# Gated linear-attention mixer followed by a squared-ReLU MLP

A Trainium2 kernel in Tile, and a series of changes to it. Each change is traced through the code, then its result is given.

The kernel runs one layer over 2048 tokens in four blocks of 512: GLA units 0 and 1 and HGRN units 2 and 3 build chunked linear attention, `out_proj` mixes the heads, and `residual` adds the input. For the projections and the MLP, fp32 operands are split into a high and a low part, and three matmuls per product accumulate in PSUM. The MLP forms seven products per grain in `up` and seven in `down`, whose sums are kept in twenty `acc` tiles. Decay, score and output work runs as Python generators that are advanced one segment at a time, and Tile derives waits and slot reuse from the traced order of writes and reads. A second layer object with `exact` set computes decays over several levels without the clamp to `LIMIT`.

## The inputs

The reference program's inputs, by name, type and shape:

~~~text
x: float32 [1, 2048, 1024]
w_in: float32 [1, 1024, 3600]
w_gk_up: float32 [1, 16, 256]
b_gk: float32 [1, 256]
gla_norm_w: float32 [1, 512]
hgrn_norm_w: float32 [1, 512]
hgrn_lower_bounds: float32 [2, 512]
w_out: float32 [1, 1024, 1024]
pre_mix_norm: float32 [1, 1024]
post_mix_norm: float32 [1, 1024]
pre_mlp_norm: float32 [1, 1024]
post_mlp_norm: float32 [1, 1024]
w_up: float32 [1, 1024, 4096]
w_down: float32 [1, 4096, 1024]
~~~

## The kernel

This version passes the check below. Parts that the changes do not touch are left out, as marked.

~~~python
from contextlib import ExitStack
import numpy as np
import concourse.bass as bass
from concourse import mybir
F32 = mybir.dt.float32
F32R = mybir.dt.float32r
I32 = mybir.dt.int32
AF = mybir.ActivationFunctionType
ALU = mybir.AluOpType
AX = mybir.AxisListType
PSUM = bass.MemoryType.PSUM
DRAM = bass.MemoryType.DRAM
P = 128
T = 2048
D = 1024
KT = D // P
FF = 4096
TB = 512
NBLK = T // TB
NCH = TB // P
TM = 1024
GF = 2
NG = FF // P // GF
WM = 528
WS = 576
PIECES = 72
NFLAG = P * (2 * NCH + 1)
EPS = 1e-6
LIMIT = 64.0
LEVELS = (64, 32, 16, 8, 4, 2, 1, 0)
GLA_SCALE = 1.0 / 16.0
GQ, GK, GV, GG, GLR, HQ, HF, HI, HG = 0, 256, 512, 1024, 1536, 1552, 2064, 2576, 3088
UNITS = (0, 2, 3, 1)
def pieces():
    out = []
    def chan(*cols):
        out.extend(("chan", half * 512, [(col, P)]) for half in range(2) for col in cols)
# ... lines 38 to 50 left out
class Weights:
    LIVE = 12
    RAW = 4
    LATE = 12
    def __init__(self, layer, store):
        self.layer, self.plan, self.raw, self.parts = layer, [], {}, {}
        self.store = store
        self.loaded = self.split = self.taken = self.freed = 0
    def add(self, n, chan=False, eng="vector"):
        self.plan.append((n, chan, eng))
    def part(self):
        y = self.layer
        return y.wp.tile([P, 2, WS], F32R, tag="w", name=y.name("w"), bufs=self.LIVE)
    def give(self, z):
        n, chan, _ = self.plan[self.split]
        hi, lo = z[:, 0, :n], z[:, 1, :n]
        if chan:
            hi, lo = (x.rearrange("p (k n) -> p k n", n=P) for x in (hi, lo))
        self.parts[self.split] = (hi, lo)
        self.split += 1
    def load(self):
        y = self.layer
        while self.loaded < len(self.plan):
            i = self.loaded
            n = self.plan[i][0]
            if i < PIECES + self.LATE:
                if i >= self.split + self.RAW:
                    return
                raw = y.wp.tile([P, WM], F32, tag="wr", name=y.name("wr"), bufs=self.RAW)[:, :n]
                (y.nc.scalar if i < self.RAW else y.nc.sync).dma_start(raw, y.io["w_mix"][i % PIECES, :, :n])
                self.raw[i] = raw
            else:
                if self.split < i or i >= self.freed + self.LIVE:
                    return
                z = self.part()
                y.nc.sync.dma_start(z[:, :, :n].bitcast(F32), self.store[i % PIECES, :, :, :n])
                self.give(z)
            self.loaded += 1
# ... lines 89 to 99 left out
    def pump(self, n):
        self.load()
        while n and self.split < PIECES + self.LATE and self.split - self.freed < self.LIVE:
            self.prep()
            n -= 1
    def take(self):
        if self.split == self.taken:
            assert self.split - self.freed < self.LIVE
            self.prep()
        self.taken += 1
        return self.parts.pop(self.taken - 1)
    def free(self, n=1):
        self.freed += n
class Layer:
    SLOTS = {"wide": 8, "ct": 15}
    def __init__(self, tc, io, consts, exact):
        self.tc, self.nc, self.io, self.c, self.exact = tc, tc.nc, io, consts, exact
        self.tag = "x" if exact else "f"
        self.n = 0
        self.load = [0.0, 0.0]
        self.share = 0.5
        self.tasks = []
        self.hold = False
        self.rs, self.hn, self.vdone, self.vg = {}, {}, {}, {}
    def run(self, wsplit, h2d, hcd, ud):
        tc = self.tc
        self.wsplit, self.h2d, self.hcd, self.ud = wsplit, h2d, hcd, ud
        with tc.tile_pool(name=f"ac{self.tag}", bufs=1, reuse_waits="tile") as self.ac:
# ... lines 128 to 130 left out
            with ExitStack() as late:
                with ExitStack() as ctx:
                    self.sb = ctx.enter_context(tc.tile_pool(name=f"sb{self.tag}", bufs=1))
                    self.ps = ctx.enter_context(tc.tile_pool(name=f"ps{self.tag}", bufs=1, space=PSUM))
                    with ExitStack() as early:
                        self.wp = early.enter_context(tc.tile_pool(name=f"wp{self.tag}", bufs=1, side="right"))
                        self.pz = early.enter_context(
                            tc.tile_pool(name=f"pz{self.tag}", bufs=1, space=PSUM, side="right"))
# ... lines 139 to 159 left out
    def name(self, s):
        self.n += 1
        return f"{s}_{self.tag}{self.n}"
    def t(self, shape, tag, dt=F32, bufs=None):
        n = self.SLOTS[tag] if bufs is None else bufs
        if self.exact and tag == "ct":
            n -= 1
        return self.sb.tile(shape, dt, tag=tag, name=self.name(tag), bufs=n)
    def ct(self, dt=F32):
        return self.t([P, TB], "ct", dt)
    def along(self):
        return self.ac.tile([P, 2 * TB], F32R, tag="act", name=self.name("act"), bufs=16)
    def stage(self):
        return self.ac.tile([P, D], F32, tag="st", name=self.name("st"), bufs=3)
    def aslots(self):
        z = self.along()
        return z[:, :TB], z[:, TB:]
    def zp(self):
        return self.pz.tile([P, TB], F32, tag="zp", name=self.name("zp"), bufs=4)
    def at(self):
        return self.ps.tile([P, TB], F32, tag="at", name=self.name("at"), bufs=4)
    def small(self, key, shape, dt=F32):
        return self.sb.tile(list(shape), dt, name=self.name(key), bufs=1)
    def after(self, x, y):
        self.nc.vector.tensor_copy(x[:, :1], y)
    def load_const(self, key):
        if not self.exact:
            self.nc.sync.dma_start(self.c[key], self.io[key])
    def static(self, key, shape):
        tl = self.small(key, shape)
        self.nc.sync.dma_start(tl, self.io[key])
        return tl
    def spawn(self, task):
        self.tasks.append(task)
        return task
    def step(self):
        if not self.exact:
            self.tasks = [t for t in self.tasks if next(t, self) is not self]
        elif not self.hold:
            self.drain()
    def drain(self, *tasks):
# ... lines 201 to 208 left out
        self.tasks = [t for t in self.tasks if t not in tasks] if tasks else []
    def split(self, hi, lo, raw, gain=None, eng=None):
        nc = self.nc
        eng = nc.vector if eng is None else eng
        if gain is None:
            nc.scalar.activation(hi, raw, AF.Copy)
            eng.tensor_sub(lo, raw, hi.bitcast(F32))
        else:
            nc.scalar.activation(hi, raw, AF.Copy, scale=gain)
            nc.vector.scalar_tensor_tensor(lo, raw, gain, hi.bitcast(F32), ALU.mult, ALU.subtract)
        return hi, lo
    def mm3(self, out, a, b, i, n):
        mm = self.nc.tensor.matmul
        mm(out, a[0], b[0], start=i == 0, stop=False)
        mm(out, a[0], b[1], start=False, stop=False)
        mm(out, a[1], b[0], start=False, stop=i == n - 1)
    def rstd(self, ss, width, n):
        nc = self.nc
        ms = self.t([P, n], "ms", bufs=4)
        nc.vector.tensor_scalar(ms, ss, 1.0 / width, EPS, ALU.mult, ALU.add)
        r = self.t([P, n], "rs", bufs=8)
        nc.gpsimd.tensor_tensor(r, ms, self.c["neghalf"][:, :n], ALU.pow)
        return r
    def sigmoid(self, out, z):
        nc = self.nc
        nc.scalar.activation(out, z, AF.Abs)
        nc.scalar.activation(out, out, AF.Exp, scale=-1.0)
        nc.scalar.activation(out, out, AF.Ln, bias=1.0)
        nc.vector.scalar_tensor_tensor(out, z, 0.0, out, ALU.min, ALU.subtract)
        nc.scalar.activation(out, out, AF.Exp)
    def plan(self):
        self.w = Weights(self, self.wsplit)
        for b in range(NBLK):
            for i, (kind, u, cols) in enumerate(pieces()):
                n = sum(n for _, n in cols) * (4 if kind == "chan" else 1)
                self.w.add(n, kind == "chan", "vector" if i < Weights.LATE and i % 2 and kind == "value" else "gpsimd")
    def mixer(self):
        for tag, n, width in (("wr", Weights.RAW, WM), ("w", Weights.LIVE, 2 * WS), ("pad", 1, 48)):
            self.wp.tile([P, width], F32R if tag == "w" else F32, tag=tag, name=self.name(tag), bufs=n)
        self.first_input()
        for b in range(NBLK):
            self.b, self.oT, self.g = b, {}, {}
            if b == NBLK - 1:
                self.pre_mlp = self.small("pre_mlp", [P, KT])
                self.nc.sync.dma_start(self.pre_mlp, self.io["pre_mlp_norm"])
                def halves():
                    wide = [self.t([P, D], "wide") for _ in range(2)]
                    return [w[:, h * 512:h * 512 + 512] for w in wide for h in range(2)]
                self.spawn(self.combine(0, halves))
            for u in UNITS:
                if u == 3 and b + 1 < NBLK:
                    self.spawn(self.stats(b + 1))
                self.hold = True
                self.unit(u)
                self.hold = False
                self.step()
            self.out_proj(b)
    def first_input(self):
        self.w.load()
        self.xs = [self.input_tile(0, 0), self.input_tile(0, 1)]
        self.pre_mix = self.static("pre_mix_norm", [P, KT])
        self.xs += [self.input_tile(0, k) for k in range(2, KT)]
        self.hn[0] = [self.split(*self.aslots(), x, self.pre_mix[:, k:k + 1]) for k, x in enumerate(self.xs)]
    def normalised(self, early):
        nc = self.nc
        self.load_const("ident")
        for _ in range(3):
            yield
        rs = self.norms(0)
        for x in early:
            nc.vector.tensor_mul(x, x, rs)
        yield
        hn = []
        for k, x in enumerate(self.xs):
            nc.vector.scalar_tensor_tensor(x, x, self.pre_mix[:, k:k + 1], rs, ALU.mult, ALU.mult)
            hn.append(self.split(*self.aslots(), x))
            yield
        self.xs = hn
    def setup_mixer(self):
        nc = self.nc
        self.load_const("cmask")
        self.normw = self.static("norm_w", [P, 8])
        self.b_gk = self.static("b_gk", [P, 2])
        wgk = self.ct()[:16, :256]
        nc.sync.dma_start(wgk, self.io["w_gk_up"])
        self.wgk = self.split(self.small("wgk", (16, 256), F32R), self.small("wgk", (16, 256), F32R), wgk)
        lbr = self.static("hgrn_lower_bounds", [P, 4, 2])
        mx, den, self.lb, self.oml = (self.small(x, (P, 4)) for x in ("lbm", "lbd", "lb", "oml"))
        e = self.small("lbe", (P, 4, 2))
        nc.vector.tensor_max(mx, lbr[:, :, 0], lbr[:, :, 1])
        for r in range(2):
            nc.vector.tensor_sub(e[:, :, r], lbr[:, :, r], mx)
        nc.scalar.activation(e, e, AF.Exp)
        nc.vector.tensor_add(den, e[:, :, 0], e[:, :, 1])
        nc.vector.reciprocal(den, den)
        nc.vector.tensor_mul(self.lb, e[:, :, 0], den)
        nc.vector.tensor_scalar(self.oml, self.lb, -1.0, 1.0, ALU.mult, ALU.add)
        self.S, self.PT, self.npt = [], [], 0
        for i in range(6):
            self.S.append(self.small("S", (P, P)))
            nc.vector.memset(self.S[-1], 0.0)
        for i in range(2 if self.exact else 3):
            self.PT.append(self.small("PT", (P, TB)))
            nc.vector.memset(self.PT[-1], 0.0)
    def stats(self, b):
        nc = self.nc
        xs = []
        out = []
        for t in range(NCH):
            x = self.t([P, D], "wide")
            nc.sync.dma_start(x, self.io["x"][b * TB + t * P:b * TB + (t + 1) * P, :])
            if b:
                yield
            ss = self.t([P, 1], "ss", bufs=6)
            nc.scalar.activation(x, x, AF.Square, accum_out=ss)
            out.append(self.rstd(ss, D, 1))
            if b:
                yield
        self.rs[b] = out
    def prepare(self, b, ahead=1):
# ... lines 329 to 332 left out
        for k in range(KT):
# ... lines 334 to 338 left out
            self.hn[b].append(self.split(*self.aslots(), xt))
    def input_tile(self, b, k):
        x = self.ct()
        self.nc.sync.dma_start(x, self.io["xT"][k * P:(k + 1) * P, b * TB:(b + 1) * TB])
        return x
# ... lines 344 to 388 left out
    def zchan(self, n):
# ... lines 390 to 401 left out
        return ps
    def values(self, u, rs=None):
        nc, c = self.nc, self.c
        hn = self.hn[self.b]
# ... lines 406 to 463 left out
    def hgrn_task(self, u, i, h, q, k, g):
        nc = self.nc
        nc.vector.tensor_scalar(k, k, self.oml[:, h:h + 1], self.lb[:, h:h + 1], ALU.mult, ALU.add)
        self.log_decay(g, k)
        nc.vector.tensor_scalar(k, k, -1.0, 1.0, ALU.mult, ALU.add)
        yield
        yield from self.tile_task(u, i, q, k, g, 1.0)
    def log_decay(self, g, f):
        nc = self.nc
        nc.scalar.activation(g, f, AF.Ln)
        if self.exact:
            small = self.t([P, TB], "cti", I32, bufs=1)
            nc.vector.tensor_scalar(small, f, 2.0 ** -40, None, ALU.is_lt)
            gs = self.ct()
            nc.scalar.activation(gs, f, AF.Ln, scale=2.0 ** 64)
            nc.vector.tensor_scalar_add(gs, gs, -64.0 * float(np.log(2.0)))
            nc.vector.copy_predicated(g, small, gs)
        else:
            m = self.t([P, 1], "fm", bufs=4)
            nc.vector.tensor_reduce(m, f, AX.X, ALU.min)
            nc.vector.tensor_tensor(self.c["fmin"], self.c["fmin"], m, ALU.min)
    def tile_task(self, u, i, q, k, g, scale):
        gla = u < 2
        heads = [(0, slice(0, 64)), (1, slice(64, P))] if gla else [(i, slice(0, P))]
        r, pts = yield from self.decays(q, k, g, scale)
        while self.vdone[u] < 3 and not self.exact:
            yield
        v, sg = self.vg[u]
        kT = self.transposed(k)
        if pts is None:
            pts = [self.next_pt() for _ in heads]
            mask = self.c["cmask"].unsqueeze(1).broadcast_to([P, NCH, P])
            for pt, (h, rows) in zip(pts, heads):
                self.scores(pt, q, k, rows, mask)
        yield
        while self.vdone[u] < 4:
            yield
        yield
        St = self.states(kT, r, v, gla, i, u if gla else 2 + 2 * (u - 2) + i)
        yield
        outs = []
        for pt, (h, rows) in zip(pts, heads):
            outs.append((h, *self.outputs(pt, q, St, v, h, rows)))
        yield
        for n, (h, o, rs) in enumerate(outs):
            og = self.ct()
            for j in range(NCH):
                cols = slice(j * P, (j + 1) * P)
                self.nc.vector.scalar_tensor_tensor(og[:, cols], o[:, cols], rs[:, j:j + 1],
                                                    sg[:, j, h * P:(h + 1) * P], ALU.mult, ALU.mult)
            outs[n] = (h, og)
        yield
        for h, og in outs:
            tr = self.at()
            for j in range(NCH):
                self.nc.tensor.transpose(tr[:, j * P:(j + 1) * P], og[:, j * P:(j + 1) * P], self.c["ident"])
            n = 2 * u + h
            self.oT[n] = self.split(*self.aslots(), tr, self.normw[:, n:n + 1])
    def decays(self, q, k, g, scale):
# ... lines 523 to 530 left out
        if not self.exact:
            mid = b3[:, :, 63]
            d = g.rearrange("p (c t) -> p c t", t=P)
            nc.vector.tensor_sub(d, b3, b3[:, :, 63:64].broadcast_to([P, NCH, P]))
            nc.vector.tensor_scalar(g, g, LIMIT / scale, -LIMIT / scale, ALU.min, ALU.max)
            f = self.t([P, NCH], "fl", bufs=4)
            nc.vector.tensor_sub(r[:, 0, :], last, mid)
            flag = c["flag_a"] if scale != 1.0 else c["flag_b"]
            nc.vector.tensor_sub(f, b3[:, :, 0], mid)
            nc.vector.tensor_max(flag, flag, f)
# ... lines 541 to 543 left out
            yield
            nc.scalar.activation(b, g, AF.Exp, scale=-scale)
            nc.scalar.activation(g, g, AF.Exp, scale=scale)
            nc.scalar.activation(r, r, AF.Exp, scale=scale)
            yield
            nc.vector.tensor_mul(k, k, b)
            nc.vector.tensor_mul(q, q, g)
            yield
            return r, None
        heads = (slice(0, 64), slice(64, P)) if scale != 1.0 else (slice(0, P),)
        pts = [self.next_pt() for _ in heads]
        for l, h in enumerate(LEVELS):
            mask = self.t([P, TB], "cti", I32, bufs=1)
            nc.sync.dma_start(mask, self.io["lmask"][l])
            if h:
                ql, kl = self.ct(), self.ct()
                nb = TB // (2 * h)
                bl, q3 = (z.rearrange("p (n w) -> p n w", w=2 * h) for z in (b, ql))
                nc.vector.tensor_sub(q3, bl, bl[:, :, h - 1:h].broadcast_to([P, nb, 2 * h]))
                nc.vector.tensor_scalar_max(kl, ql, 0.0)
                nc.vector.tensor_scalar_min(ql, ql, 0.0)
                nc.scalar.activation(ql, ql, AF.Exp, scale=scale)
                nc.scalar.activation(kl, kl, AF.Exp, scale=-scale)
                nc.vector.tensor_mul(ql, ql, q)
                nc.vector.tensor_mul(kl, kl, k)
            else:
                ql, kl = q, k
            for rows, pt in zip(heads, pts):
                self.scores(pt, ql, kl, rows, mask.rearrange("p (c t) -> p c t", t=P))
        nc.scalar.activation(r[:, 0, :], last, AF.Exp, scale=scale)
        e = self.ct()
        e3 = e.rearrange("p (c t) -> p c t", t=P)
        nc.vector.tensor_sub(e3, b3[:, :, P - 1:P].broadcast_to([P, NCH, P]), b3)
        nc.scalar.activation(e, e, AF.Exp, scale=scale)
        nc.vector.tensor_mul(k, k, e)
        nc.scalar.activation(b, b, AF.Exp, scale=scale)
        nc.vector.tensor_mul(q, q, b)
        yield
        return r, pts
    def next_pt(self):
        self.npt += 1
        return self.PT[self.npt % len(self.PT)]
    def scores(self, pt, q, k, rows, mask):
        nc = self.nc
        sc = self.at()
        for j in range(NCH):
            a, m, e = j * P, j * P + 64, (j + 1) * P
            nc.tensor.matmul(sc[0:64, a:e], k[rows, a:m], q[rows, a:e], start=True, stop=True)
            nc.tensor.matmul(sc[64:P, m:e], k[rows, m:e], q[rows, m:e], start=True, stop=True)
        pt3, sc3 = (z.rearrange("p (c t) -> p c t", t=P) for z in (pt, sc))
        nc.vector.copy_predicated(pt3[0:64], mask[0:64], sc3[0:64])
        nc.vector.copy_predicated(pt3[64:P, :, 64:], mask[64:P, :, 64:], sc3[64:P, :, 64:])
    def transposed(self, k):
        nc = self.nc
        tr = self.at()
        for j in range(NCH):
            nc.tensor.transpose(tr[:, j * P:(j + 1) * P], k[:, j * P:(j + 1) * P], self.c["ident"])
        kT = self.ct()
        nc.scalar.activation(kT, tr, AF.Copy)
        return kT
    def states(self, kT, r, v, gla, i, si):
        nc = self.nc
        U = self.at()
        for j in range(NCH):
            cols = slice(j * P, (j + 1) * P)
            if gla:
                for h in range(2):
                    rows = slice(64 * h, 64 * h + 64)
                    nc.tensor.matmul(U[rows, cols], kT[:, j * P + 64 * h:j * P + 64 * h + 64],
                                     v[:, j, h * P:(h + 1) * P], start=True, stop=True)
            else:
                nc.tensor.matmul(U[:, cols], kT[:, cols], v[:, j, i * P:(i + 1) * P], start=True, stop=True)
        S = self.S[si]
        St = self.ct()
        for j in range(NCH):
            cols = slice(j * P, (j + 1) * P)
            dst = St[:, (j + 1) * P:(j + 2) * P] if j < NCH - 1 else S
            if self.exact:
                if j == 0:
                    nc.vector.tensor_copy(St[:, cols], S)
                nc.vector.tensor_scalar_mul(dst, St[:, cols], r[:, 0, j:j + 1])
                nc.vector.tensor_add(dst, dst, U[:, cols])
            else:
                if j == 0:
                    nc.vector.tensor_scalar_mul(St[:, cols], S, r[:, 1, 0:1])
                nc.vector.tensor_add(dst, St[:, cols], U[:, cols])
                if j < NCH - 1:
                    nc.vector.tensor_scalar(dst, dst, r[:, 0, j:j + 1], r[:, 1, j + 1:j + 2], ALU.mult, ALU.mult)
                else:
                    nc.vector.tensor_scalar_mul(dst, dst, r[:, 0, j:j + 1])
        return St
    def outputs(self, pt, q, St, v, h, rows):
        nc = self.nc
        o = self.at()
        ss = self.t([P, NCH], "ss4", bufs=4)
        for j in range(NCH):
            cols = slice(j * P, (j + 1) * P)
            nc.tensor.matmul(o[:, cols], pt[:, cols], v[:, j, h * P:(h + 1) * P], start=True, stop=False)
            nc.tensor.matmul(o[:, cols], q[rows, cols], St[rows, cols], start=False, stop=True)
        sq = self.t([P, P], "sq", bufs=1)
        for j in range(NCH):
            nc.scalar.activation(sq, o[:, j * P:(j + 1) * P], AF.Square, accum_out=ss[:, j:j + 1])
        return o, self.rstd(ss, P, NCH)
    def out_proj(self, b):
        nc = self.nc
        mix = [self.t([P, D], "wide") for _ in range(NCH)]
        ss = [self.t([P, 2], "ssm", bufs=8) for _ in range(NCH)]
        heads = [2 * u + h for u in UNITS for h in range(2)]
        def part(z, t, w, ks):
            for i in ks:
                a = tuple(s[:, t * P:(t + 1) * P] for s in self.oT[heads[i]])
                self.mm3(z, a, w[i], i, KT)
        def evac(z, t, half):
            nc.scalar.activation(mix[t][:, half * 512:half * 512 + 512], z, AF.Copy)
            junk = self.ct()
            nc.scalar.activation(junk, z, AF.Square, accum_out=ss[t][:, half:half + 1])
        if b + 1 < NBLK:
            self.hn[b + 1] = []
            nxt = self.prepare(b + 1)
        else:
            self.ops = {(0, i): [] for i in self.ORDER}
            st = [self.stage(), self.stage()]
            for x in st:
                self.after(x, self.rs[b][0])
            self.first = [self.up_raw(0, half, x) for half, x in enumerate(st)]
            nxt = self.first_left()
        w, zs = [], []
        for t in range(NCH):
            self.w.pump(2)
            zs.append(self.zp())
            for i in range(6):
                if t == 0:
# ... lines 676 to 714 left out
    def first_left(self):
        for i in self.ORDER[:2]:
            yield from self.left(0, i, self.ct, self.ops[0, i], self.aslots)
    def residual(self, t0, h1, ss, delay):
        nc = self.nc
        tok = slice(t0, t0 + P)
        for _ in range(3 * delay):
            yield
        x = self.t([P, D], "wide")
        nc.sync.dma_start(x, self.io["x"][tok, :])
        tot = self.t([P, 1], "ss", bufs=6)
        nc.vector.tensor_add(tot, ss[:, 0:1], ss[:, 1:2])
        r = self.rstd(tot, D, 1)
        yield
        nc.vector.scalar_tensor_tensor(h1, h1, r, self.post, ALU.mult, ALU.mult)
        nc.vector.tensor_add(h1, h1, x)
        tot = self.t([P, 1], "ss", bufs=6)
        nc.scalar.activation(x, h1, AF.Square, accum_out=tot)
        r = self.rstd(tot, D, 1)
        yield
        nc.sync.dma_start(self.io["out"][tok, :], h1)
        nc.vector.tensor_scalar_mul(x, h1, r)
        yield
        for hh in range(2):
            tr = self.at()
            for j in range(4):
                kk = hh * 4 + j
                nc.tensor.transpose(tr[:, j * P:(j + 1) * P], x[:, kk * P:(kk + 1) * P], self.c["ident"])
            st = self.ct()
            nc.scalar.activation(st, tr, AF.Copy)
            yield
            nc.sync.dma_start(
                self.h2d[hh * 512:hh * 512 + 512, tok].rearrange("(k p) t -> p k t", p=P),
                st.rearrange("p (k t) -> p k t", t=P))
    def combine(self, s, new):
        nc = self.nc
        t0 = s * TM
        for j in range(4):
            tiles = new()
            def load(k, m):
                raw = tiles.pop()
                at = t0 + m * TB
                nc.sync.dma_start(raw, self.h2d[k * P:(k + 1) * P, at:at + TB])
                nc.scalar.activation(raw, raw, AF.Copy, scale=self.pre_mlp[:, k:k + 1])
                return raw
            def keep(i, tile):
                nc.sync.dma_start(self.hcd[i, s, j], tile)
# ... lines 762 to 781 left out
    def left(self, s, i, raws, out, pair):
        for j in range(4):
            raw = raws()
            self.nc.sync.dma_start(raw, self.hcd[i, s, j])
            yield
            out.append(self.parts(*pair(), raw))
    def tt(self, out, a, b, op, n=512):
        nc = self.nc
        dve, pool = 0.2 + n / 960, 0.1 + n / 400
        if self.load[1] + pool < self.share * (self.load[0] + dve):
            self.load[1] += pool
            nc.gpsimd.tensor_tensor(out, a, b, op)
        else:
            self.load[0] += dve
            nc.vector.tensor_tensor(out, a, b, op)
    def parts(self, hi, lo, raw, n=512):
        self.nc.scalar.activation(hi, raw, AF.Copy)
        self.tt(lo, raw, hi.bitcast(F32), ALU.subtract, n)
        return hi, lo
    ORDER = (0, 5, 1, 6, 4, 3, 2)
    BANK = {0: "X", 1: "X", 5: "Y", 6: "Y", 3: "Y", 4: "Z", 2: "Z"}
    def up_raw(self, g, half, r):
        self.nc.sync.dma_start(r, self.io["w_up"][g, half])
        return r.rearrange("p (k n) -> p k n", k=4)
    def open_up(self, ctx):
        tc = self.tc
        self.upw = ctx.enter_context(
            tc.tile_pool(name=f"upw{self.tag}", bufs=1, reuse_waits="tile", side="right"))
        self.xy = ctx.enter_context(
            tc.tile_pool(name=f"xy{self.tag}", bufs=1, space=PSUM, reuse_waits="tile", side="right"))
    def up(self):
        nc, io, tc = self.nc, self.io, self.tc
        with ExitStack() as ctx:
            upa = pz = None
            early = []
            def new(tag, n, dt=F32, width=512):
                sb = upa if tag in ("ev", "a") else self.upw
                return sb.tile([P, width], dt, tag=tag, name=self.name(tag), bufs=n)
# ... lines 820 to 825 left out
            def pair():
                return self.aslots() if self.place else (new("a", 24, F32R), new("a", 24, F32R))
            def quarters():
                return [x[:, h * 512:h * 512 + 512] for x in (self.stage(), self.stage()) for h in range(2)]
            def left(s, i):
                if ops.get((s, i)):
                    return
                ops[s, i] = []
                self.place = self.ORDER.index(i) < 4
                for _ in self.left(s, i, lambda: new("raw", 4), ops[s, i], pair):
                    pass
# ... lines 837 to 846 left out
                def t():
                    return new("t", 5).rearrange("p (k n) -> p k n", k=4)
# ... lines 849 to 871 left out
            def product(n):
                s, g = divmod(n, NG)
                bank, keep = {}, {}
                for i in self.ORDER:
                    b = self.BANK[i]
                    first = b not in bank
                    if first:
                        bank[b] = (pz if b == "Z" else self.xy).tile([P, TB], F32, tag=b, name=self.name(b), bufs=2)
# ... lines 880 to 888 left out
                    def ev():
                        if upa is None:
                            if not early:
                                x = self.stage()
                                early.extend((x[:, 512:], x[:, :512]))
                            return early.pop()
                        return new("ev", 13)
                    def add(a, b, op=ALU.add):
                        c = ev()
                        self.tt(c, a, b, op)
                        return c
                    def plus(key):
                        c = ev()
                        self.load[0] += 0.69
                        nc.vector.tensor_tensor(c, z, keep[key], ALU.add)
                        return c
                    def square(c):
                        nc.scalar.activation(c, c, AF.Square)
                        return c
                    def relu(c):
                        nc.scalar.activation(c, c, AF.Relu)
                        return square(c)
                    def store(op, c):
                        keep[op] = c
                        nc.sync.dma_start(self.ud[op, s, g], c)
# ... lines 914 to 952 left out
            def begins(x):
                slot, _, n, what = x
                return slot <= 7 and (what not in self.ORDER[4:] if isinstance(what, int) else what == "right" or slot <= 6)
# ... lines 956 to 975 left out
            upa = ctx.enter_context(tc.tile_pool(name=f"upa{self.tag}", bufs=1, reuse_waits="tile"))
            pz = ctx.enter_context(tc.tile_pool(name=f"z{self.tag}", bufs=1, space=PSUM, reuse_waits="tile"))
# ... lines 978 to 985 left out
    DOWN = (0, 4, 5, 1, 6, 2, 3)
    LAST = ((0, 0), (4, 0), (0, 1), (5, 0), (4, 1), (1, 0), (5, 1), (6, 0), (1, 1), (2, 0), (6, 1), (3, 0),
            (2, 1), (3, 1))
    GRAN = tuple((s, q) for s in range(2) for q in range(2))
    def down_raw(self, kb, f, h, raw):
        self.nc.sync.dma_start(raw, self.io["w_down"][kb, f, h])
        return raw
    def keep_right(self, w, i, z):
        hi, lo = self.parts(self.along(), self.along(), z, 1024)
        w[i] = [(hi[:, k * 512:k * 512 + 512], lo[:, k * 512:k * 512 + 512]) for k in range(2)]
    def down_left(self, m, raw):
        n, i = self.seq[m]
        kb, (s, q) = n // 4, self.GRAN[n % 4]
        view = self.ud[i, s, 2 * kb:2 * kb + 2].rearrange("k p t -> p k t")
        self.nc.sync.dma_start(raw.rearrange("p (k t) -> p k t", k=2), view[:, :, q * 256:q * 256 + 256])
# ... lines 1001 to 1003 left out
        def keep(i, z):
            self.keep_right(w, i, z)
        def diff(out, x, y):
            self.tt(out, x, y, ALU.subtract, 1024)
            return out
# ... lines 1009 to 1026 left out
    def down_input(self, m, raws, pair):
# ... lines 1028 to 1035 left out
        yield
    def first_down(self, new):
        self.wd, self.u = {}, {}
        self.seq = [(n, i) for n in range(4 * FF // 512) for i in self.DOWN]
        b11, b12 = (self.down_raw(0, f, h, self.stage()) for f, h in ((0, 0), (0, 1)))
        yield
        def diff(x, y, out=None):
            out = new("wr", 4, F32, 1024) if out is None else out
            self.tt(out, x, y, ALU.subtract, 1024)
            return out
# ... lines 1046 to 1076 left out
    def down(self):
        nc, io, tc = self.nc, self.io, self.tc
        with ExitStack() as ctx:
            sb = self.sb = ctx.enter_context(tc.tile_pool(name=f"dn{self.tag}", bufs=1, reuse_waits="tile"))
            ps = ctx.enter_context(tc.tile_pool(name=f"dnp{self.tag}", bufs=1, space=PSUM, reuse_waits="tile"))
            def new(tag, n, dt=F32, width=512):
                return sb.tile([P, width], dt, tag=tag, name=self.name(tag), bufs=n)
            def wide():
                return new("wr", 4, F32, D)
            for tag, n, dt, width in (("acc", 20, F32, D), ("raw", 4, F32, D), ("u", 6, F32R, D)):
                new(tag, n, dt, width)
            nkb = FF // 512
            acc, rows, bank, tails, gains = {}, {}, {}, [], []
            self.load = [0.0, 0.0]
            def grow(n, key, z, cols):
                p = n % 4
                if (p, key) not in acc:
                    acc[p, key] = new("acc", 20, F32, D)
                    nc.scalar.activation(acc[p, key], z, AF.Copy)
                    return
                a = acc[p, key]
                self.load[0] += 1.25
                nc.vector.tensor_add(a[:, cols], a[:, cols], z[:, cols])
            def closed(n, key, xs):
                m, half = {"c11": (0, 0), "c12": (0, 1), "c22": (1, 1), "c21": (1, 0)}[key]
                s, q = self.GRAN[n % 4]
                p = n % 4
                t0 = s * TM + m * TB + q * 256
                if (p, m) not in rows:
                    rows[p, m] = [(new("ssm", 8, F32, 2), {}) for _ in range(2)]
                for x in xs:
                    ss, parts = rows[p, m][x]
                    y = parts[half] = acc[p, key][:, x * 512:x * 512 + 512]
                    nc.scalar.activation(new("y", 1), y, AF.Square, accum_out=ss[:, half:half + 1])
                    gains.append((y, self.post[:, half * 512:half * 512 + 512]))
                if len(parts) == 2:
                    if xs == (1,) or xs == (0,) and m:
                        tails.append(self.finish_row(t0 + x * P, ss, parts, wide()))
                    else:
                        whole = {half: acc[p, {(0, 0): "c11", (0, 1): "c12", (1, 1): "c22", (1, 0): "c21"}[m, half]]
                                 for half in parts}
                        tails.append(self.finish(t0, rows[p, m], whole, len(xs)))
            def product(n, i, xs=(0, 1)):
                kb = n // 4
                begin, end = kb == 0, kb == nkb - 1
                hi, lo = self.u[n, i]
                b = self.BANK[i]
                own = n, b, xs if b == "Y" else 0
                if own not in bank:
                    bank[own] = ps.tile([P, 2 * TB], F32, tag=b, name=self.name(b), bufs=2 if b == "Y" else 1)
                z = bank[own]
                cols = slice(xs[0] * TB, xs[-1] * TB + TB)
                loaded = (n, b, "loaded", xs) in bank
                bank[n, b, "loaded", xs] = True
                if end and i == 5:
                    nc.scalar.activation(z[:, cols], acc[n % 4, "a"][:, cols], AF.Copy)
                    loaded = True
                for x in xs:
                    tok = slice(x * P, x * P + P)
                    zx = z[:, x * TB:x * TB + TB]
                    mm = nc.tensor.matmul
                    for k in range(2):
                        whi, wlo = self.wd[kb][i][k]
                        mm(zx, hi[:, k, tok], whi, start=not loaded and k == 0, stop=False, skip_group_check=loaded)
                        mm(zx, hi[:, k, tok], wlo, start=False, stop=False, skip_group_check=loaded)
                        mm(zx, lo[:, k, tok], whi, start=False, stop=k == 1, skip_group_check=loaded)
                key = {0: "a", 4: "c22", 5: "c12", 1: "c11", 6: "c22", 2: "c12", 3: "c21"}[i]
                grow(n, key, z, cols)
                gain()
                if end and i in (1, 6, 2, 3):
                    closed(n, key, xs)
            def gain():
                for y, post in gains:
                    self.tt(y, y, post, ALU.mult)
                gains.clear()
            todo = []
            for m, (n, i) in enumerate(self.seq):
                last = n == 4 * nkb - 1
                todo.append((m, 3, "step", m))
                if m % 2 == 0 and m:
                    todo.append((m - 8 - 3 * last, 0, "load", m))
                    todo.append((m - 4 - 3 * last, 1, "input", m))
                if n % 4 == 0 and n:
                    if i == self.DOWN[0]:
                        todo.append((m - 14, 2, "weights", m))
                    todo.append((m - 6, 2, "weights", m))
            todo.sort(key=lambda x: x[:2])
            gens = {}
            for _, _, what, m in todo:
                n, i = self.seq[m]
                if what == "step":
# ... lines 1168 to 1179 left out
                    for x in parts:
                        ended, tails = tails, []
                        product(*x)
                        tails = [y for y in ended if next(y, self) is not self] + tails
                elif what == "load":
                    u = (lambda: new("u", 6, F32R, D)) if m < len(self.seq) - 8 else (
                        lambda: new("acc", 20, F32, D).bitcast(F32R))
                    gens[m] = self.down_input(m, lambda: new("raw", 4, F32, D), lambda u=u: (u(), u()))
                    next(gens[m])
                elif what == "input":
                    next(gens.pop(m))
                else:
                    if ("w", n) not in gens:
                        gens["w", n] = self.down_weights(n // 4, wide)
                    next(gens["w", n])
            gain()
            while tails:
                tails = [x for x in tails if next(x, self) is not self]
    def scale(self, ss):
        tot = self.t([P, 1], "ss", bufs=6)
        self.nc.vector.tensor_scalar(tot, ss[:, 0:1], ss[:, 1:2], D * EPS, ALU.add, ALU.add)
        r = self.t([P, 1], "rs", bufs=8)
        self.load[1] += 0.8
        self.nc.gpsimd.tensor_tensor(r, tot, self.c["neghalf"][:, :1], ALU.pow)
        return r
    def finish(self, t0, rows, parts, nx):
        nc = self.nc
        for x in range(nx):
            r = self.scale(rows[x][0])
            for a in parts.values():
                a = a[:, x * 512:x * 512 + 512]
                nc.scalar.activation(a, a, AF.Copy, scale=r)
            yield
        for half, a in parts.items():
            self.load[1] += 1.3
            dst = self.io["out"][t0:t0 + nx * P, half * 512:half * 512 + 512].rearrange("(x p) n -> p x n", p=P)
            nc.gpsimd.dma_start(dst, a[:, :nx * 512].rearrange("p (x n) -> p x n", x=nx), accum_op=ALU.add)
            yield
    def finish_row(self, t0, ss, parts, h1):
        nc, out = self.nc, self.io["out"][t0:t0 + P, :]
        nc.sync.dma_start(h1, out)
        r = self.scale(ss)
        for half, a in parts.items():
            hc = slice(half * 512, half * 512 + 512)
            nc.vector.scalar_tensor_tensor(a, a, r, h1[:, hc], ALU.mult, ALU.add)
            nc.sync.dma_start(out[:, hc], a)
        yield
def build(tc, io, force=False):
    nc = tc.nc
    nc.scalar.preload_act_table_set("natural_log_exp_and_others")
    with ExitStack() as ctx:
        ent = ctx.enter_context
        cp = ent(tc.tile_pool(name="consts", bufs=1))
        dp = ent(tc.tile_pool(name="scratch", bufs=1, space=DRAM))
        c = {}
        def const(key, shape, val):
            c[key] = cp.tile(shape, F32, name=f"c_{key}")
            nc.vector.memset(c[key], val)
        c["ident"] = cp.tile([P, P], F32, name="c_ident")
        c["cmask"] = cp.tile([P, P], I32, name="c_cmask")
# ... lines 1240 to 1244 left out
        c["verdict"] = cp.tile([1, 1], I32, name="c_verdict")
        wsplit = dp.tile([PIECES, P, 2, WM], F32, name="w_split")
        h2d = dp.tile([D, T], F32, name="h2_scratch")
        hcd = dp.tile([7, T // TM, 4, P, TB], F32, name="h2_operands")
        ud = dp.tile([7, T // TM, NG, P, TB], F32, name="u_operands")
# ... lines 1250 to 1255 left out
_OUT = "out"
def _layout(inp):
# ... lines 1258 to 1286 left out
    for h in LEVELS:
# ... lines 1288 to 1291 left out
        lm.append(np.tile(m.astype(np.int32), (1, NCH)))
    out["lmask"] = np.stack(lm)
    return out
def kernel(**inputs):
# ... lines 1296 to 1300 left out
    for name, a in _layout(inputs).items():
        arrays[f"in_{name}"] = a
        io[name] = nc.dram_tensor(f"in_{name}", a.shape, mybir.dt.from_np(a.dtype), kind="ExternalInput").ap()
    io["out"] = nc.dram_tensor("out_0", (T, D), F32, kind="ExternalOutput").ap()
# ... lines 1305 to 1309 left out
~~~

## The check

Each version is built for the chip and then run in the instruction-level simulator with its race detector on. The run must end, and the outputs must be finite and agree with the reference within bounds. A version can fail by a data race (a PSUM bank conflict among them), a semaphore race, a deadlock, NaN or inf, wrong values, a read of memory that it has not written, or a refusal by the build. The simulator fills memory that was never written with NaN and refuses most reads of bytes that still belong to an earlier tile. Tile gives a tile its slot at its first write; tiles of one tag take their slots in the order in which the code first writes them, while other ready work may be reordered; a deadlock over slots is found when the kernel is built.

## Change 1, to the kernel above

This one passes the check and is taken as given; some later changes start from it.

~~~diff
--- before.py
+++ after.py
@@ -303,6 +303,10 @@
         nc.vector.reciprocal(den, den)
         nc.vector.tensor_mul(self.lb, e[:, :, 0], den)
         nc.vector.tensor_scalar(self.oml, self.lb, -1.0, 1.0, ALU.mult, ALU.add)
+        if not self.exact:
+            x = self.stage()
+            nc.vector.memset(x, 0.0)
+            self.queries = [x[:, :TB], x[:, TB:]]
         self.S, self.PT, self.npt = [], [], 0
         for i in range(6):
             self.S.append(self.small("S", (P, P)))
@@ -485,7 +489,7 @@
     def tile_task(self, u, i, q, k, g, scale):
         gla = u < 2
         heads = [(0, slice(0, 64)), (1, slice(64, P))] if gla else [(i, slice(0, P))]
-        r, pts = yield from self.decays(q, k, g, scale)
+        r, pts, qs = yield from self.decays(q, k, g, scale)
         while self.vdone[u] < 3 and not self.exact:
             yield
         v, sg = self.vg[u]
@@ -493,8 +497,8 @@
         if pts is None:
             pts = [self.next_pt() for _ in heads]
             mask = self.c["cmask"].unsqueeze(1).broadcast_to([P, NCH, P])
-            for pt, (h, rows) in zip(pts, heads):
-                self.scores(pt, q, k, rows, mask)
+            for pt, qh, (h, rows) in zip(pts, qs, heads):
+                self.scores(pt, qh, k, rows, mask)
         yield
         while self.vdone[u] < 4:
             yield
@@ -502,8 +506,8 @@
         St = self.states(kT, r, v, gla, i, u if gla else 2 + 2 * (u - 2) + i)
         yield
         outs = []
-        for pt, (h, rows) in zip(pts, heads):
-            outs.append((h, *self.outputs(pt, q, St, v, h, rows)))
+        for pt, qh, (h, rows) in zip(pts, qs, heads):
+            outs.append((h, *self.outputs(pt, qh, St, v, h, rows if self.exact else slice(0, P))))
         yield
         for n, (h, o, rs) in enumerate(outs):
             og = self.ct()
@@ -547,9 +551,11 @@
             nc.scalar.activation(r, r, AF.Exp, scale=scale)
             yield
             nc.vector.tensor_mul(k, k, b)
-            nc.vector.tensor_mul(q, q, g)
-            yield
-            return r, None
+            qs = self.queries if scale != 1.0 else [q]
+            for qh, rows in zip(qs, (slice(0, 64), slice(64, P)) if scale != 1.0 else (slice(0, P),)):
+                nc.vector.tensor_mul(qh[rows], q[rows], g[rows])
+            yield
+            return r, None, qs
         heads = (slice(0, 64), slice(64, P)) if scale != 1.0 else (slice(0, P),)
         pts = [self.next_pt() for _ in heads]
         for l, h in enumerate(LEVELS):
@@ -579,7 +585,7 @@
         nc.scalar.activation(b, b, AF.Exp, scale=scale)
         nc.vector.tensor_mul(q, q, b)
         yield
-        return r, pts
+        return r, pts, [q] * len(heads)
     def next_pt(self):
         self.npt += 1
         return self.PT[self.npt % len(self.PT)]
~~~

## Change 2, on top of change 1

This one passes the check and is taken as given; a later change starts from it.

~~~diff
--- before.py
+++ after.py
@@ -660,7 +660,8 @@
                 a = tuple(s[:, t * P:(t + 1) * P] for s in self.oT[heads[i]])
                 self.mm3(z, a, w[i], i, KT)
         def evac(z, t, half):
-            nc.scalar.activation(mix[t][:, half * 512:half * 512 + 512], z, AF.Copy)
+            hc = slice(half * 512, half * 512 + 512)
+            nc.vector.tensor_mul(mix[t][:, hc], z, self.post[:, hc])
             junk = self.ct()
             nc.scalar.activation(junk, z, AF.Square, accum_out=ss[t][:, half:half + 1])
         if b + 1 < NBLK:
@@ -732,8 +733,7 @@
         nc.vector.tensor_add(tot, ss[:, 0:1], ss[:, 1:2])
         r = self.rstd(tot, D, 1)
         yield
-        nc.vector.scalar_tensor_tensor(h1, h1, r, self.post, ALU.mult, ALU.mult)
-        nc.vector.tensor_add(h1, h1, x)
+        nc.vector.scalar_tensor_tensor(h1, h1, r, x, ALU.mult, ALU.add)
         tot = self.t([P, 1], "ss", bufs=6)
         nc.scalar.activation(x, h1, AF.Square, accum_out=tot)
         r = self.rstd(tot, D, 1)
~~~

## Change 3, on top of change 1

~~~diff
--- before.py
+++ after.py
@@ -592,11 +592,17 @@
     def scores(self, pt, q, k, rows, mask):
         nc = self.nc
         sc = self.at()
+        pt3, sc3 = (z.rearrange("p (c t) -> p c t", t=P) for z in (pt, sc))
+        if rows == slice(0, P) and not self.exact:
+            for j in range(NCH):
+                cols = slice(j * P, (j + 1) * P)
+                nc.tensor.matmul(sc[:, cols], k[:, cols], q[:, cols], start=True, stop=True)
+            nc.vector.copy_predicated(pt3, mask, sc3)
+            return
         for j in range(NCH):
             a, m, e = j * P, j * P + 64, (j + 1) * P
             nc.tensor.matmul(sc[0:64, a:e], k[rows, a:m], q[rows, a:e], start=True, stop=True)
             nc.tensor.matmul(sc[64:P, m:e], k[rows, m:e], q[rows, m:e], start=True, stop=True)
-        pt3, sc3 = (z.rearrange("p (c t) -> p c t", t=P) for z in (pt, sc))
         nc.vector.copy_predicated(pt3[0:64], mask[0:64], sc3[0:64])
         nc.vector.copy_predicated(pt3[64:P, :, 64:], mask[64:P, :, 64:], sc3[64:P, :, 64:])
     def transposed(self, k):
@@ -1092,7 +1098,7 @@
             for tag, n, dt, width in (("acc", 20, F32, D), ("raw", 4, F32, D), ("u", 6, F32R, D)):
                 new(tag, n, dt, width)
             nkb = FF // 512
-            acc, rows, bank, tails, gains = {}, {}, {}, [], []
+            acc, rows, bank, places, tails, gains = {}, {}, {}, {}, [], []
             self.load = [0.0, 0.0]
             def grow(n, key, z, cols):
                 p = n % 4
@@ -1112,16 +1118,21 @@
                     rows[p, m] = [(new("ssm", 8, F32, 2), {}) for _ in range(2)]
                 for x in xs:
                     ss, parts = rows[p, m][x]
-                    y = parts[half] = acc[p, key][:, x * 512:x * 512 + 512]
+                    y = z = acc[p, key][:, x * 512:x * 512 + 512]
                     nc.scalar.activation(new("y", 1), y, AF.Square, accum_out=ss[:, half:half + 1])
-                    gains.append((y, self.post[:, half * 512:half * 512 + 512]))
+                    if len(xs) == 1:
+                        if (m, x) not in places:
+                            places[m, x] = new("acc", 20, F32, D)
+                        z = places[m, x][:, half * 512:half * 512 + 512]
+                    parts[half] = z
+                    gains.append((z, y, self.post[:, half * 512:half * 512 + 512]))
                 if len(parts) == 2:
                     if xs == (1,) or xs == (0,) and m:
                         tails.append(self.finish_row(t0 + x * P, ss, parts, wide()))
                     else:
                         whole = {half: acc[p, {(0, 0): "c11", (0, 1): "c12", (1, 1): "c22", (1, 0): "c21"}[m, half]]
                                  for half in parts}
-                        tails.append(self.finish(t0, rows[p, m], whole, len(xs)))
+                        tails.append(self.finish(t0, rows[p, m], parts if len(xs) == 1 else whole, len(xs)))
             def product(n, i, xs=(0, 1)):
                 kb = n // 4
                 begin, end = kb == 0, kb == nkb - 1
@@ -1152,8 +1163,8 @@
                 if end and i in (1, 6, 2, 3):
                     closed(n, key, xs)
             def gain():
-                for y, post in gains:
-                    self.tt(y, y, post, ALU.mult)
+                for z, y, post in gains:
+                    self.tt(z, y, post, ALU.mult)
                 gains.clear()
             todo = []
             for m, (n, i) in enumerate(self.seq):
~~~

Non-exact full-row `scores` now computes whole 128-column products under one mask, and `down` writes the gained halves of single-row closings into new `acc` tiles kept in `places`. Two things are to be checked: whether each `places` tile gets an `acc` slot from work that does not wait behind it, and whether `cmask` excludes every entry of `sc[64:P]` in the first 64 columns of each chunk.

`acc` has 20 slots, filled by five keys for each of four grains. The last four loads take pairs of `acc` tiles as operands, eight in all, and `places` takes one per `(m, x)`, four more. Grains 0 to 2 give back 15 slots: three `a` tiles after the copy at product 5, and twelve once their `finish` has scaled and sent them. Those instructions read no `places` tile, so each new tile gets a slot.

The new branch runs for the HGRN units, whose `rows` is `slice(0, P)`. In `decays`, `g` is the running log decay less its value at position 63, clamped to ±64. `k` is multiplied by `Exp` of `-g` and `q` by `Exp` of `g`, so a key after 63 and a query before 63 can each carry e^64.

The new `sc[:, cols]` product multiplies those two; the earlier code computed `sc[64:P]` only over `m:e`. Fp32 ends near e^88.7, which gates just under one half reach over 127 steps. The corner becomes inf in the `at` tile, and the mask acts only afterwards, in `copy_predicated`. A zero mask there would keep `pt3` clean on a chip; the check's finiteness rule is what breaks.

Verdict: it produces NaN or inf.

Result: the version produced NaN or inf.

~~~text
NonfiniteError: at_f220_1204 has 16 nonfinite elements, 0.0244140625%
~~~

## Change 4, on top of change 2

~~~diff
--- before.py
+++ after.py
@@ -660,8 +660,7 @@
                 a = tuple(s[:, t * P:(t + 1) * P] for s in self.oT[heads[i]])
                 self.mm3(z, a, w[i], i, KT)
         def evac(z, t, half):
-            hc = slice(half * 512, half * 512 + 512)
-            nc.vector.tensor_mul(mix[t][:, hc], z, self.post[:, hc])
+            nc.scalar.activation(mix[t][:, half * 512:half * 512 + 512], z, AF.Copy)
             junk = self.ct()
             nc.scalar.activation(junk, z, AF.Square, accum_out=ss[t][:, half:half + 1])
         if b + 1 < NBLK:
~~~

`evac` goes back to a plain scalar-engine copy of `z` into `mix`, while `residual` keeps its single instruction that multiplies `h1` by `r` and adds `x`. Two things are to be checked: whether `self.post` is applied exactly once on the path from `z` through `mix` to `h1`, and whether `ss` holds the squares of the values that `r` is meant to normalise.

`evac` stores a plain `AF.Copy` of `z` in `mix`, so nothing multiplies the row there. The row then reaches `residual` as `h1`. In the version it starts from, the only arithmetic between the first `rstd` and the second `Square` is `nc.vector.scalar_tensor_tensor(h1, h1, r, x, ALU.mult, ALU.add)`, that is h1 · r + x. `self.post` appears in neither line. The factor is applied zero times on the path from `z` through `mix` to `h1`, where one is needed.

`ss[t]` takes its two columns from `Square` of `z` with `accum_out`, one per half, and `residual` adds them before `rstd(tot, D, 1)`. So `r` normalises exactly the values that `mix` holds, and this place is right; but `r` is one number per token and cannot stand in for a gain per column.

The mixer branch enters the residual sum normalised but without its gain. `h1` is sent to `out` and, normalised again, through `h2d` into the MLP. All instructions are ordered by Tile; the formula itself is short of a factor, so the values are wrong.

Verdict: it gives wrong values.

Result: the version gave wrong values.

~~~text
output 0 (1, 2048, 1024): relative error 7.475e-01 (under 2e-2 is asked for); farthest at (0, 1483, 272): 60.096946716308594 for -182.58116149902344
~~~

## Change 5, on top of change 1

~~~diff
--- before.py
+++ after.py
@@ -1092,7 +1092,7 @@
             for tag, n, dt, width in (("acc", 20, F32, D), ("raw", 4, F32, D), ("u", 6, F32R, D)):
                 new(tag, n, dt, width)
             nkb = FF // 512
-            acc, rows, bank, tails, gains = {}, {}, {}, [], []
+            acc, rows, bank, places, tails, gains = {}, {}, {}, {}, [], []
             self.load = [0.0, 0.0]
             def grow(n, key, z, cols):
                 p = n % 4
@@ -1112,16 +1112,21 @@
                     rows[p, m] = [(new("ssm", 8, F32, 2), {}) for _ in range(2)]
                 for x in xs:
                     ss, parts = rows[p, m][x]
-                    y = parts[half] = acc[p, key][:, x * 512:x * 512 + 512]
+                    y = z = acc[p, key][:, x * 512:x * 512 + 512]
                     nc.scalar.activation(new("y", 1), y, AF.Square, accum_out=ss[:, half:half + 1])
-                    gains.append((y, self.post[:, half * 512:half * 512 + 512]))
+                    if len(xs) == 1:
+                        if (m, x) not in places:
+                            places[m, x] = new("acc", 20, F32, D)
+                        z = places[m, x][:, half * 512:half * 512 + 512]
+                    parts[half] = z
+                    gains.append((z, y, self.post[:, half * 512:half * 512 + 512]))
                 if len(parts) == 2:
                     if xs == (1,) or xs == (0,) and m:
                         tails.append(self.finish_row(t0 + x * P, ss, parts, wide()))
                     else:
                         whole = {half: acc[p, {(0, 0): "c11", (0, 1): "c12", (1, 1): "c22", (1, 0): "c21"}[m, half]]
                                  for half in parts}
-                        tails.append(self.finish(t0, rows[p, m], whole, len(xs)))
+                        tails.append(self.finish(t0, rows[p, m], parts if len(xs) == 1 else whole, len(xs)))
             def product(n, i, xs=(0, 1)):
                 kb = n // 4
                 begin, end = kb == 0, kb == nkb - 1
@@ -1152,8 +1157,8 @@
                 if end and i in (1, 6, 2, 3):
                     closed(n, key, xs)
             def gain():
-                for y, post in gains:
-                    self.tt(y, y, post, ALU.mult)
+                for z, y, post in gains:
+                    self.tt(z, y, post, ALU.mult)
                 gains.clear()
             todo = []
             for m, (n, i) in enumerate(self.seq):
~~~

Single-row closings in `down` now write their gained halves into new `acc` tiles held in `places`, and `finish` or `finish_row` reads them there. Two things are to be checked: whether each `places` tile gets one of the 20 `acc` slots from work that does not wait behind it, and whether `gain` has written both halves before `finish` or `finish_row` reads `parts`.

Five keys on four grains fill the 20 `acc` slots. `len(self.seq)` is 224, so the loads with m = 216, 218, 220 and 222 each take a pair of `acc` tiles, eight in all, with `input` entries at steps 211 to 215. The final grain, n = 31, adds one `places` tile per `(m, x)`, four. Twelve further tiles stand against the 15 of grains 0 to 2: three `a` tiles, released after the copy at product 5, and twelve released by `finish`. Its scalings and accumulating DMAs touch those grains' `acc` tiles and `rows`, never `places`. The last `finish`, created at step 216, advances over the next products; the first `places` write comes in the `gain()` after `(1, 0)`, sixth in `LAST`. No slot is waited for in a circle.

`product` calls `gain()` before `closed`, so a closing's gains are written in the following product. The tails in `ended` advance only after that `product` returns, and after the loop a last `gain()` precedes `while tails`. Both 512-wide halves of `parts` are therefore written before `finish`, with `nx` 1, or `finish_row` reads them.

Verdict: it passes the check.

Result: the version passed the check.

## Change 6, on top of change 1

~~~diff
--- before.py
+++ after.py
@@ -497,8 +497,8 @@
         if pts is None:
             pts = [self.next_pt() for _ in heads]
             mask = self.c["cmask"].unsqueeze(1).broadcast_to([P, NCH, P])
-            for pt, qh, (h, rows) in zip(pts, qs, heads):
-                self.scores(pt, qh, k, rows, mask)
+            for pt, (h, rows) in zip(pts, heads):
+                self.scores(pt, q, k, rows, mask)
         yield
         while self.vdone[u] < 4:
             yield
~~~

`tile_task` now passes `q` to `scores` instead of the per-head `qh`, while `outputs` still receives `qh` from `qs`. Two things are to be checked: whether `q` holds the decayed queries in the rows of each GLA head when `scores` reads it, and whether `scores` and `outputs` use queries with the same scaling.

In the non-exact branch of `decays`, `nc.vector.tensor_mul(k, k, b)` rescales `k` in place by `Exp` of -scale · g. For a GLA unit `scale != 1.0`, so `qs` is `self.queries`, and `nc.vector.tensor_mul(qh[rows], q[rows], g[rows])` writes the decayed queries there. `q` is only read. When `scores` now gets `q`, its rows 0 to 63 and 64 to 127 hold queries without their decay. An entry for key s and query t carries exp(-scale · g[s]) alone, where exp(scale · (g[t] - g[s])) is meant.

`outputs` still receives `qh`, which does carry exp(scale · g). Its two matmuls accumulate in one PSUM tile: `pt` times `v` from the undecayed queries, and `qh` times `St` from the decayed ones. The two terms thus use different scalings, and the missing factor differs by token and channel, so the `rstd` of the head cannot absorb it.

The HGRN units are untouched, since their `qs` is `[q]`, written in place. Units 0 and 1 feed wrong heads into `out_proj` in all four blocks, so the output values are wrong.

Verdict: it gives wrong values.

Result: the version gave wrong values.

~~~text
output 0 (1, 2048, 1024): relative error 3.533e-01 (under 2e-2 is asked for); farthest at (0, 1297, 827): -137.6658935546875 for 64.75023651123047
~~~

## Change 7, on top of change 1

~~~diff
--- before.py
+++ after.py
@@ -497,8 +497,8 @@
         if pts is None:
             pts = [self.next_pt() for _ in heads]
             mask = self.c["cmask"].unsqueeze(1).broadcast_to([P, NCH, P])
-            for pt, qh, (h, rows) in zip(pts, qs, heads):
-                self.scores(pt, qh, k, rows, mask)
+            for pt, (h, rows) in zip(pts, heads):
+                self.scores(pt, q, k, rows, mask)
         yield
         while self.vdone[u] < 4:
             yield
@@ -506,8 +506,8 @@
         St = self.states(kT, r, v, gla, i, u if gla else 2 + 2 * (u - 2) + i)
         yield
         outs = []
-        for pt, qh, (h, rows) in zip(pts, qs, heads):
-            outs.append((h, *self.outputs(pt, qh, St, v, h, rows if self.exact else slice(0, P))))
+        for pt, (h, rows) in zip(pts, heads):
+            outs.append((h, *self.outputs(pt, q, St, v, h, rows)))
         yield
         for n, (h, o, rs) in enumerate(outs):
             og = self.ct()
~~~

`tile_task` now passes `q` to both `scores` and `outputs`, with each head's own `rows`, and `qs` from `decays` is no longer used there. Two things are to be checked: whether `q` itself holds the decayed queries for the GLA units after `decays` returns, and whether the tile behind `self.queries`, written but no longer read, is still given and released a slot properly.

For the GLA units `decays` sets `qs = self.queries` and executes `nc.vector.tensor_mul(qh[rows], q[rows], g[rows])`. The destination is the `stage` tile; `q` is a source only and still holds undecayed queries when `decays` returns. `k`, by contrast, has been multiplied in place by `Exp` of -scale · g. `scores` then forms q[t] · k[s] with the factor exp(-scale · g[s]) and without exp(scale · g[t]). `outputs` multiplies the same bare `q[rows]` by `St[rows]`, so the state term lacks that factor too. The factor varies by channel inside the contraction, so the later `rstd` per token cannot restore it.

The tile behind `self.queries` gets its slot at the memset and has the memset and the `tensor_mul` writes as accessors. They wait for no later `st` tile, and with the two `stage()` tiles of the last `out_proj` the count is three, the number of slots. This place holds.

The fault is the first place alone. HGRN units write `q` in place through `[q]` and stay right, while heads 0 to 3, from units 0 and 1, are wrong in every block.

Verdict: it gives wrong values.

Result: the version gave wrong values.

~~~text
output 0 (1, 2048, 1024): relative error 2.175e-01 (under 2e-2 is asked for); farthest at (0, 1272, 480): -122.0501937866211 for 1.923498511314392
~~~
